# A change to a kernel

A Trainium2 kernel in raw Bass. Each change is traced through the code before it is run; then its result is given, and at the end why.

## The inputs

From the reference program:

~~~python
D_MODEL = 1024
BATCH = 1
SEQ = 512
DEPTH = 1
CHUNK = 64
EPS = 1e-6
SSD_WIDTH = D_MODEL // 2
SSD_HEAD_DIM = 64
SSD_HEADS = SSD_WIDTH // SSD_HEAD_DIM
SSD_GROUPS = 2
SSD_HEADS_PER_GROUP = SSD_HEADS // SSD_GROUPS
SSD_STATE = 128
CONV_WIDTH = 4
SSD_CONV_CH = SSD_WIDTH + 2 * SSD_GROUPS * SSD_STATE
DIFF_WIDTH = D_MODEL - SSD_WIDTH
DIFF_HEADS = 4
DIFF_VDIM = DIFF_WIDTH // DIFF_HEADS
DIFF_QKDIM = DIFF_VDIM // 2
ROPE_DIM = DIFF_QKDIM // 4
ROPE_THETA = 500000.0
Q_BLOCK = 128
QK_COLS = DIFF_HEADS * 2 * DIFF_QKDIM
SPLITS = (SSD_WIDTH,
          SSD_WIDTH + SSD_CONV_CH,
          SSD_WIDTH + SSD_CONV_CH + SSD_HEADS,
          SSD_WIDTH + SSD_CONV_CH + SSD_HEADS + QK_COLS,
          SSD_WIDTH + SSD_CONV_CH + SSD_HEADS + 2 * QK_COLS)
IN_COLS = SPLITS[-1] + DIFF_WIDTH
MIX_WIDTH = SSD_WIDTH + DIFF_WIDTH
PEER_HEADS = 8
N_KEYS = 128
N_EXPERTS = N_KEYS * N_KEYS
PEER_KEY_DIM = 256
PEER_HALF = PEER_KEY_DIM // 2
PEER_TOPK = 16
def setup_inputs(seed: int = 0) -> dict:
    key = jax.random.key(seed)
    ks = jax.random.split(key, 24)
    f32 = jnp.float32
    nrm = lambda k, shape, sc: jax.random.normal(k, shape, f32) * sc
    L = DEPTH
    dt0 = jnp.exp(jax.random.uniform(ks[5], (L, SSD_HEADS), f32) * (math.log(0.1) - math.log(0.001)) + math.log(0.001))
    return {
        'x': nrm(ks[0], (BATCH, SEQ, D_MODEL), 1.0),
        'mix_norm_w': 1.0 + nrm(ks[1], (L, D_MODEL), 0.05),
        'w_in': nrm(ks[2], (L, D_MODEL, IN_COLS), D_MODEL ** -0.5),
        'conv_w': nrm(ks[3], (L, CONV_WIDTH, SSD_CONV_CH), CONV_WIDTH ** -0.5),
        'conv_b': nrm(ks[4], (L, SSD_CONV_CH), 0.02),
        'dt_bias': dt0 + jnp.log(-jnp.expm1(-dt0)),
        'a_log': jnp.log(jax.random.uniform(ks[6], (L, SSD_HEADS), f32, 1.0, 16.0)),
        'd_skip': 1.0 + nrm(ks[7], (L, SSD_HEADS), 0.1),
        'ssd_norm_w': 1.0 + nrm(ks[8], (L, SSD_WIDTH), 0.05),
        'q_norm_w': 1.0 + nrm(ks[9], (L, DIFF_QKDIM), 0.05),
        'k_norm_w': 1.0 + nrm(ks[10], (L, DIFF_QKDIM), 0.05),
        'lambda_q1': nrm(ks[11], (L, DIFF_QKDIM), 0.1),
        'lambda_k1': nrm(ks[12], (L, DIFF_QKDIM), 0.1),
        'lambda_q2': nrm(ks[13], (L, DIFF_QKDIM), 0.1),
        'lambda_k2': nrm(ks[14], (L, DIFF_QKDIM), 0.1),
        'subln_w': 1.0 + nrm(ks[15], (L, DIFF_VDIM), 0.05),
        'w_out': nrm(ks[16], (L, MIX_WIDTH, D_MODEL), MIX_WIDTH ** -0.5),
        'ffn_norm_w': 1.0 + nrm(ks[17], (L, D_MODEL), 0.05),
        'peer_w_q': nrm(ks[18], (L, D_MODEL, PEER_HEADS * PEER_KEY_DIM), D_MODEL ** -0.5),
        'peer_sub_keys': nrm(ks[19], (L, PEER_HEADS, 2, N_KEYS, PEER_HALF), PEER_HALF ** -0.5),
        'peer_u': nrm(ks[20], (L, N_EXPERTS, D_MODEL), D_MODEL ** -0.5),
        'peer_v': nrm(ks[21], (L, N_EXPERTS, D_MODEL), 0.5),
    }
def setup_inputs(seed=0):
    import zlib
    import numpy as np
    out = dict(_drawn_inputs(seed))
    spreads = {}
    factors = {}
    for name, (base, spread) in spreads.items():
        noise = np.random.default_rng([zlib.crc32(name.encode()), seed]).standard_normal(out[name].shape)
        drawn = base * np.exp(spread * noise) if base else spread * noise
        out[name] = __import__('jax').numpy.asarray(drawn.astype(out[name].dtype))
    for name, factor in factors.items():
        out[name] = (out[name] * factor).astype(out[name].dtype)
    return out
~~~

## The kernel

This version passes the check below. Parts that the changes do not touch are left out, as marked.

~~~python
import math
import numpy as np
import concourse.bass as bass
from concourse import mybir
from contextlib import ExitStack
F32 = mybir.dt.float32
I32 = mybir.dt.int32
U32 = mybir.dt.uint32
BF16 = mybir.dt.bfloat16
ALU = mybir.AluOpType
ACT = mybir.ActivationFunctionType
AXX = mybir.AxisListType.X
P = 128
SEQ, DM = 512, 1024
NB = SEQ // P
KC = DM // P
HALF = 512
SSDW, HD, NH, NG, NST = 512, 64, 8, 2, 128
HPG = NH // NG
STRIP = 32
# ... lines 21 to 26 left out
PH, TOPK, NKEY, NEXP = 8, 16, 128, 128 * 128
NSLOT = PH * TOPK
NEG = -3.0e38
NHALFW = 4
RING = 5
LAG = 44
MORE = 8
HB = NB // 2
HT = HB * P
UNIT = 2 * TOPK
NUNIT = HB * NSLOT // UNIT
# ... lines 38 to 43 stand in the diff
IN_TILES = (COL_XBC, COL_XBC + 512, COL_Z, COL_Q, COL_K, COL_V)
R_DTB, R_ALOG, R_D, R_QN, R_KN, R_L = 0, 8, 16, 24, 88, 152
NROW = R_L + 4 * 64
C_ID, C_IOTA, C_TRI, C_COS, C_SIN = 0, 128, 256, 384, 384 + NB * RD
NCONST = C_SIN + NB * RD
V_MIX, V_SSD, V_SUB, V_CW, V_CB = 0, 8, 12, 13, 13 + CB * CONVW
# ... lines 50 to 56 stand in the diff
def bc(ap, axis, n):
    a = ap.unsqueeze(axis)
    shape = list(a.shape)
    shape[axis] = n
    return a.broadcast_to(shape)
# ... lines 62 to 79 left out
def work_order():
    on = lambda names, b: [(n, b) for n in names.split()]
    many = lambda name, first, end: [(name, i) for i in range(first, end)]
    stream = row_stream()
    place = [0]
    def rows(m):
        out = []
        while place[0] < len(stream) and (m or stream[place[0]][0] not in ("ru", "rv")):
            item = stream[place[0]]
            m -= item[0] in ("ru", "rv")
# ... lines 90 to 96 stand in the diff
    o += on("S1 M", 1) + on("qs q1", 0) + on("k", 1) + on("S2", 1) + on("q2", 0) + on("ks k1", 0) + on("v", 0) + on("S3", 1)
    o += on("k2", 0) + on("v", 1) + many("qt", 0, 4)
    def attention(first, end, after, between):
        out = on("A", first) + on("A", first + 1) + between[:1] + on("c", first) + between[1:]
        for i in range(first, end):
# ... lines 102 to 140 left out
    after = {i: many("x", 9 + i, min(10 + i, 16)) for i in range(8)}
# ... lines 142 to 155 left out
    first, second, sums, keys, columns = pick(1)
    between = {9: [first], 10: [second, sums], 11: [keys], 12: [columns] + rows(1)}
    after = {}
    for i in range(8, 16):
        after[i] = many("W", i + 1, min(i + 2, 16)) + (between[i] if i in between else rows({8: 3, 13: 1, 14: 3, 15: 0}[i]))
    after[15] = on("T", 2)
# ... lines 162 to 164 left out
    o += many("W", 16, 20) + many("K", 8, 10) + pick(2) + rows(7) + many("W", 20, 24) + many("K", 10, 12)
    o += rows(12) + many("W", 24, 28) + many("K", 12, 14) + pick(3) + rows(9) + many("W", 28, 32) + on("gl", 0) + many("K", 14, 16)
    def cost(item):
        kind, n = item
        if kind == "yc":
# ... lines 170 to 181 stand in the diff
        work += on("y", n) + rows(2) + on("yc", n) + rows(1)
# ... lines 183 to 194 stand in the diff
    o += work[w:]
    g = 0
    for k, j in enumerate(range(FIRSTJ, NKEY)):
        if 0 < g < NGRP - 1:
            o += on("oh", g + 1)
        o += rows(1)
        if k >= 3:
            o += [("gm", n) for n in range(max(0, g - 3), g) if ("gm", n) not in o]
        o += on("gl", j) + on("og", g)
        g += 1
# ... lines 205 to 211 stand in the diff
    for n in range(LATE + 1, NUNIT):
        first, second, sums, keys, columns = pick(n)
        o += rows(14) + [first] + rows(14) + [second] + rows(6) + [sums] + rows(6) + [keys] + rows(6) + [columns] + rows(18)
    o += rows(NSLOT * 2 * HB) + many("fin", 0, 2)
    return o
def block_program(nc, x, x_t, w_in, w_dt, w_out, w_q, keys_t, u, u_t, v, rows, ffn_w, cols, consts, out, away, x_kept):
    ctx = ExitStack()
    with ctx:
        def sb(name, shape, dt=F32):
            return ctx.enter_context(nc.sbuf_tensor(name, shape, dt))
        def sem(name):
            return ctx.enter_context(nc.semaphore(name))
        X = sb("X", [P, NB, DM])
        Y = sb("Y", [P, NB, DM])
        T8 = sb("T8", [P, 2, KC, HT])
        BIG = sb("BIG", [P, NKEY * HT])
        place = [0]
# ... lines 229 to 235 left out
        XBC = part(CB * (HT + CONVW - 1), "XBC").rearrange("p (c n) -> p c n", c=CB)
# ... lines 237 to 245 left out
        QT = part(DH * HT, "QT").rearrange("p (h n) -> p h n", h=DH)
# ... lines 247 to 261 left out
        place[0] = FREEJ * HT
# ... lines 263 to 267 left out
        SCR = BIG[:, place[0]:]
        SCRJ = place[0] // HT
        HBUF = BIG[:, :].rearrange("p (j t) -> p j t", t=HT)
        ISELS = SCR[:, 1152:1664].rearrange("p (b j k) -> p b j k", b=HB, j=2)
        CONST = sb("CONST", [P, 2 * P])
        COLS = sb("COLS", [P, NCOLP])
        IDENT = CONST[:, C_ID:C_ID + P]
        IOTA = CONST[:, C_IOTA:C_IOTA + NKEY]
        TRI = TRIC[:, 0:P]
        COS, SIN = TRIC[:, P:P + NB * RD], TRIC[:, P + NB * RD:P + 2 * NB * RD]
        SS = sb("SS", [P, 8 * NB])
        DT = sb("DT", [P, NB, NH])
        DTS = sb("DTS", [P, 6, NB * NH])
        DA = sb("DA", [P, NB, NH])
        ACS = sb("ACS", [P, NB, 2 * NH])
        EACS = sb("EACS", [P, NB, NH])
# ... lines 284 to 289 stand in the diff
        NMX = sb("NMX", [P, 2, 2])
        SUMS = sb("SUMS", [P, DH * NB, 2])
        RS = sb("RS", [P, 3, DH])
        NSQ = sb("NSQ", [P, NB, NG + DH])
# ... lines 294 to 298 left out
        SQT = Q2F[:, 0:KC * HT].rearrange("p (c n) -> p c n", n=HT)
        WC = sb("WC", [P, 8])
        G = sb("G", [P, NB, NSLOT])
        IDX = sb("IDX", [P, HB, NSLOT], I32)
# ... lines 303 to 308 stand in the diff
            nh = 4 if kind == 2 else 2
            m, place = (KT3[:, :, :].rearrange("p a n -> p (a n)") if kind == 1 else SCR[:, 0:1152]), [0]
            def part(n):
                place[0] += n
# ... lines 313 to 325 left out
        ONEHOT = X[:, HB:NB, :].rearrange("p q (a i k) -> p q a i k", a=2, i=NTOK)
        STREAM = [T8[:, 0, 0:4, :].rearrange("p c n -> p (c n)"), T8[:, 0, 4:8, :].rearrange("p c n -> p (c n)"),
                  Y[:, HB, :], Y[:, HB + 1, :]]
        NS = len(STREAM)
        def u_place(j):
# ... lines 331 to 336 stand in the diff
        ld_t_upper, w_first, ld_t_first = sem("ld_t_upper"), sem("w_first"), sem("ld_t_first")
        ld_id, ld_par, ld_fw, ld_keys, ones_set = (sem(n) for n in ("ld_id", "ld_par", "ld_fw", "ld_keys", "ones_set"))
        w_full = [sem(f"w_full{i}") for i in range(NHALFW)]
        sq_done, rs_half, rs_done, y_ready, t_full, t_done = (sem(n) for n in (
            "sq_done", "rs_half", "rs_done", "y_ready", "t_full", "t_done"))
        proj_full, proj_free, fill_full, fill_done, conv_done, xc_done, halo_done = (sem(n) for n in (
            "proj_full", "proj_free", "fill_full", "fill_done", "conv_done", "xc_done", "halo_done"))
        dt_step, dt_act, da_ready = sem("dt_step"), sem("dt_act"), sem("da_ready")
        dab_ready, ssd_in, ssd_in_free, seg_full, seg_ready, seg_exp = (sem(n) for n in (
            "dab_ready", "ssd_in", "ssd_in_free", "seg_full", "seg_ready", "seg_exp"))
        m_ready, xdt_ready, y_full, yoff_full, st_full, y_free, st_ready, y_sq = (sem(n) for n in (
            "m_ready", "xdt_ready", "y_full", "yoff_full", "st_full", "y_free", "st_ready", "y_sq"))
        qk_ready, qk_sq = sem("qk_ready"), sem("qk_sq")
        ut_full, ut_done = sem("ut_full"), sem("ut_done")
        sc_full, mx_ready, exp_done, at_ready, att_full, att_done, pv_full, o_sq = (sem(n) for n in (
            "sc_full", "mx_ready", "exp_done", "at_ready", "att_full", "att_done", "pv_full", "o_sq"))
        yrs_half, yrs_done = sem("yrs_half"), sem("yrs_done")
        res_full, res_free = sem("res_full"), sem("res_free")
        q2_full, q2_done, ks_full, ks_done = (sem(n) for n in ("q2_full", "q2_done", "ks_full", "ks_done"))
        chosen, g_raw, g_exp, idx_ready = (sem(n) for n in ("chosen", "g_raw", "g_exp", "idx_ready"))
        ld_upper = sem("ld_upper")
        t_late, dense_keys, n_half, f_half = sem("t_late"), sem("dense_keys"), sem("n_half"), sem("f_half")
        used, h_ready, gelu_done = sem("used"), sem("h_ready"), sem("gelu_done")
        row_in = [sem(f"row_in{i}") for i in range(RING + MORE)]
        sel_ready, selt_full, selt_done = sem("sel_ready"), sem("selt_full"), sem("selt_done")
        oh_i, oh_abs, oh_ja, gb_full, gm_done, gc_done, gw_done = (sem(n) for n in (
            "oh_i", "oh_abs", "oh_ja", "gb_full", "gm_done", "gc_done", "gw_done"))
        u_in, v_in = [sem(f"u_in{i}") for i in range(NS)], [sem(f"v_in{i}") for i in range(NS)]
# ... lines 365 to 370 stand in the diff
        JOB = {s: n for s, n in nth(("x", "dt", "acs", "z", "q", "k", "v", "qt")).items()}
        fills = [s for s in JOB if s[0] == "x" and s[1] >= CB]
# ... lines 373 to 383 stand in the diff
                done[1] += 1
        WEIGHED = {j: n for n, j in enumerate(j for j in range(NKEY) if KW[j])}
        COPIED = {g: n for n, g in enumerate(g for g in range(NGRP) if JS[g] < NKEY)}
        kind_of = lambda n: 2 if n >= NUNIT else int(n >= LATE)
        CHOSEN = nth(("r",))
        EXPS = nth(("e",))
# ... lines 390 to 396 stand in the diff
            def opened(step, name, at, guard, end):
                first = RING + at // DM if name == "XBC" else rows_until(step) + in_use[name] + 1
                return first_of[name] + at, first, guard, end
            tile = lambda name, at: ("gl", min(FIRSTJ, (first_of[name] + at) // HT - 1))
# ... lines 401 to 412 left out
        def ring_places():
            free, found, count, last_in = list(range(RING)), [], [0] * (RING + MORE), {}
            left, now, opened = [list(sp) for sp in SPACES], [None] * MORE, {}
            for s, step in enumerate(ROWSEQ):
# ... lines 417 to 428 left out
                at = now[k - RING][0] if k >= RING else None
# ... lines 430 to 434 left out
        PLACES = ring_places()
        CLOSED = {}
# ... lines 437 to 441 left out
        def row_place(s):
            k, _, _, at, _ = PLACES[s]
            return UV[:, k, :] if k < RING else BIG[:, at:at + DM]
# ... lines 445 to 473 left out
        def _(sp):
# ... lines 475 to 557 left out
        def _(pe):
# ... lines 559 to 564 left out
            def transpose_block(kind, b):
                for c in range(2):
# ... lines 567 to 572 left out
                    if T_BANK(kind, b):
                        pe.wait_ge(exp_done, 16 * (b // 2 + 1))
                        bank = PS[T_BANK(kind, b) + c]
                    elif (kind, b, c) == (1, 2, 0):
                        pe.wait_ge(y_ready, y_count(1, 2))
                        bank = PS[2]
                    elif kind == 1:
                        bank = bank_01(0 if b == 2 else c, *turned(b)[c])
                    else:
                        bank = bank_01(c, ut_done, 2 * b + c + 1)
# ... lines 583 to 626 left out
            def x_weights(n, cb, c):
                at = c * (HALF // 2) + cb % 2 * P
# ... lines 629 to 718 left out
            def values(i):
                b, h = i // DH, i % DH
                pe.wait_ge(att_done, i + 1)
                if i % 8 == 0:
                    pe.wait_ge(y_free, 6 * (i // 8 + 1))
                elif h == 0 and v_bank(b) == 2:
                    pe.wait_ge(y_ready, y_count(1, b - 1))
                elif h == 0:
                    bank_01(1, y_ready, y_count(1, b))
                for kb in range(b + 1):
                    last = nc.tensor.matmul(PS[v_bank(b)][:, h * P:(h + 1) * P], AT[:, kb * P:(kb + 1) * P],
                                            V[:, kb, h * P:(h + 1) * P], start=(kb == 0), stop=(kb == b))
                last.then_inc(pv_full, 1)
            wo_at = [0, 0]
            for step, i in ORDER:
# ... lines 734 to 746 left out
                elif step == "dt" and i == 0:
                    pe.wait_ge(ld_par, 48)
                    bank = next_bank()
# ... lines 750 to 760 left out
                elif step == "dt":
                    pe.wait_ge(proj_free, drained("dt", 0))
                    bank = next_bank()
# ... lines 764 to 767 left out
                elif step == "acs":
                    pe.wait_ge(da_ready, 1)
                    bank = next_bank()
# ... lines 771 to 785 left out
                elif step == "qt":
                    half, src, b = i // 4, (Q, K)[(i // 2 + i // 4) % 2], i % 2
                    pe.wait_ge(qk_ready, i + 1)
                    bank = next_bank()
# ... lines 790 to 814 left out
                elif step == "K":
# ... lines 816 to 820 left out
                    bank = bank_01(i % 2, ks_done, i + 1)
                    for k in range(4):
                        hj = 4 * c + k
                        pe.wait_ge(q2_done, 2 * PH * half + hj + 1)
# ... lines 825 to 828 left out
                elif step == "gl":
# ... lines 830 to 834 left out
                    pe.wait_ge(u_in[i % NS], 16 * (i // NS + 1))
                    if i >= 4:
                        pe.wait_ge(ge_done, i - 3)
                        if KW[i - 4]:
# ... lines 839 to 847 stand in the diff
                        last = nc.tensor.transpose(PS[4 + 3 * i][:, a * P:(a + 1) * P], src, IDENT)
                    last.then_inc(selt_full, 1)
                elif step == "og":
                    pe.wait_ge(oh_i, i + 1)
                    pe.wait_ge(oh_ja, i + 1)
                    if i in (0, 3):
                        pe.wait_ge(selt_done, 4 if i else 2)
                    if i >= 4:
                        pe.wait_ge(gm_done, i - 3)
                        if i - 4 in COPIED:
                            pe.wait_ge(gc_done, COPIED[i - 4] + 1)
                    bank = PS[4 + i % 4][:, :].rearrange("p (j t) -> p j t", t=NTOK)
                    for k in range(NTOK):
                        last = nc.tensor.matmul(bank[:, :, k], ONEHOT[:, i % 2, 0, k, :], ONEHOT[:, i % 2, 1, k, :],
# ... lines 862 to 871 left out
            pe.wait_ge(gm_done, NGRP - 2)
            pe.wait_ge(gc_done, sum(g < NGRP - 2 for g in COPIED))
# ... lines 874 to 876 left out
            pe.wait_ge(gm_done, NGRP)
            pe.wait_ge(gc_done, len(COPIED))
            for j in range(3):
                v_products(j, 1).then_inc(vd_full, 1)
            pe.wait_ge(ge_done, NKEY)
# ... lines 882 to 895 left out
        def _(act):
# ... lines 897 to 909 left out
            for b in (2, 3):
                act.wait_ge(ld_x[b], 16)
                nc.scalar.activation(Y[:, b, :], X[:, b, :], ACT.Square, accum_out=SS[:, b:b + 1]).then_inc(sq_done, 1)
# ... lines 913 to 921 left out
            for step, i in ORDER:
# ... lines 923 to 997 left out
                elif step == "qt":
                    half, dst, b = i // 4, (QT, KT)[(i // 2 + i // 4) % 2], i % 2
                    at = (b if dst is QT else 2 * half + b) * P
# ... lines 1001 to 1010 left out
                elif step == "A" and i < 2 * DH or step == "E":
# ... lines 1012 to 1015 left out
                    for j in range(2):
                        nc.scalar.activation(PP[:, i % 2, j, 0:P * (b + 1)], PS[4 + 2 * (i % 2) + j][:, 0:P * (b + 1)],
                                             ACT.Exp, bias=NMX[:, i % 2, j:j + 1],
                                             accum_out=SUMS[:, i, j:j + 1]).then_inc(exp_done, 1)
# ... lines 1020 to 1026 left out
                elif step == "nq":
                    act.wait_ge(pv_full, DH * (i + 1))
                    for h in range(DH):
                        nc.scalar.activation(TMP[:, 1, h * P:(h + 1) * P], PS[v_bank(i)][:, h * P:(h + 1) * P], ACT.Square,
                                             accum_out=NSQ[:, i, NG + h:NG + h + 1]).then_inc(o_sq, 1)
# ... lines 1032 to 1047 left out
                elif step == "Q":
                    act.wait_ge(res_free, RES[("R1", i)] + 1)
                    act.wait_ge(t_full, t_count(i) + 2)
                    nc.scalar.activation(Y[:, i, :], X[:, i, :], ACT.Square,
                                         accum_out=SS[:, i:i + 1]).then_inc(sq_done, 1)
# ... lines 1053 to 1074 left out
                elif step == "W":
# ... lines 1076 to 1080 left out
                    nc.scalar.activation(Q2[:, q_at(i // (2 * PH), i % (2 * PH)), :], PS[w_bank(i)][:, 0:HT], ACT.Copy).then_inc(q2_done, 1)
# ... lines 1082 to 1090 left out
                elif step == "hg":
                    act.wait_ge(h_ready, i + 1)
                    nc.scalar.activation(HG[:, i % 2, :], HG[:, i % 2, :], ACT.Gelu).then_inc(gelu_done, 1)
                elif step == "gl":
                    act.wait_ge(hd_full, i + 1)
                    n, bank = KW[i], PS[(i + 2) % 4]
                    if i < FIRSTJ and i in CLOSED:
# ... lines 1098 to 1106 stand in the diff
                        act.wait_ge(sc_away, 16)
                        act.wait_ge(idx_ready, LATE)
                        act.wait_ge(selt_done, 2 * HB)
                        act.wait_ge(used, CLOSED[FIRSTJ] + 1)
                    act.wait_ge(gm_done, i + 1)
                    nc.scalar.activation(HBUF[:, JS[i]:NKEY, i * NTOK:(i + 1) * NTOK],
                                         PS[4 + i % 4].rearrange("p (j t) -> p j t", t=NTOK)[:, JS[i]:NKEY, :],
                                         ACT.Copy).then_inc(gc_done, 1)
# ... lines 1115 to 1120 stand in the diff
                    nc.scalar.activation(KT3[:, 3, i * P:(i + 1) * P], PS[4 + 3 * i][:, 2 * P:3 * P], ACT.Copy,
                                         scale=-1.0).then_inc(selt_done, 1)
                elif step == "oh":
# ... lines 1124 to 1129 stand in the diff
                        t = i * NTOK + k
                        nc.scalar.activation(ONEHOT[:, i % 2, 1, k, :], IOTA, ACT.Abs, bias=KT3[:, 1, t:t + 1],
                                             scale=-1.0).then_inc(oh_abs, 1)
                    for k in range(ACT_FROM[i % 2], NTOK):
                        t = i * NTOK + k
# ... lines 1135 to 1138 left out
            for n in range(2):
                act.wait_ge(out_ready, 3 + n)
                part = slice(n * HALF, (n + 1) * HALF)
                nc.scalar.dma_start(out[(NB - 1) * P:NB * P, part], X[:, NB - 1, part]).then_inc(stored, 16)
        @block.vector
        def _(dve):
            seq = [0]
            def link(ins):
                seq[0] += 1
                ins.then_inc(dve_seq, 1)
                dve.wait_ge(dve_seq, seq[0])
            tt, ts, stt = nc.vector.tensor_tensor, nc.vector.tensor_scalar, nc.vector.scalar_tensor_tensor
# ... lines 1151 to 1153 left out
            def evacuate_transposes(b):
                dve.wait_ge(t_full, t_count(b) + 1)
                src = PS[2 if b == 2 else T_BANK(1, b)][:, :].rearrange("p (i n) -> p i n", n=P)
                tt(T8[:, b // 2, 0:4, b % 2 * P:(b % 2 + 1) * P], src, bc(WC[:, 0:4], 2, P), ALU.mult).then_inc(t_done, 1)
# ... lines 1158 to 1168 left out
            tt(SQT[:, 0:2, :], SQT[:, 0:2, :], SQT[:, 2:4, :], ALU.add).then_inc(sq_v, 1)
            for half in range(2):
                if half == 0:
                    dve.wait_ge(scale_full, 1)
                    inverse_mean(NORM0, PS[0][:, 0:HT], DM).then_inc(rs_half, 1)
# ... lines 1174 to 1180 left out
                if half:
                    for b in range(2):
                        ts(DIAG[:, b, :], IDENT, SS[:, 2 + b:3 + b], None, ALU.mult).then_inc(diag_ready, 1)
# ... lines 1184 to 1323 left out
            def choose(b, h):
                n = b * (PH // 2) + h // 2
                _, _, TOPV, _, TOPS, _, TOPI, _, _ = pick_space(kind_of(n))
# ... lines 1327 to 1333 left out
            def choose_sums(b, h):
                n = b * (PH // 2) + h // 2
                _, CAND, TOPV, _, TOPS, POS, _, _, _ = pick_space(kind_of(n))
                nh = TOPS.shape[1]
                h0 = h % nh
                if h0 == 0:
                    dve.wait_ge(chosen, CHOSEN[("r", b * PH + h + nh - 1)] + 1)
# ... lines 1341 to 1346 left out
            def choice_space(n):
                b, q = n // 4, n % 4
                TABLE, _, _, ISELU, TOPS, POS, TOPI, PAB, VAL = pick_space(kind_of(n))
# ... lines 1350 to 1354 left out
            def rows_of_choice(n):
                b, q, nh, to, isel, table, TOPS, POS, TOPI, PAB, VAL = choice_space(n)
# ... lines 1357 to 1371 left out
            def columns_of_choice(n):
                b, q, nh, to, isel, table, TOPS, POS, TOPI, PAB, VAL = choice_space(n)
# ... lines 1374 to 1381 left out
                else:
                    link(last)
                    stt(IDX[:, b, q * UNIT:(q + 1) * UNIT], isel[:, 1, :], float(NKEY), isel[:, 0, :],
                        ALU.mult, ALU.add).then_inc(idx_ready, 1)
# ... lines 1386 to 1390 left out
            def onehots(g):
                if g >= 2:
                    dve.wait_ge(gb_full, g - 1)
                if g % (NGRP // HB) == 0:
# ... lines 1395 to 1406 stand in the diff
                    convolve(i)
                elif step == "hl":
                    dve.wait_ge(conv_done, CB)
                    nc.vector.tensor_copy(XBC[:, :, 0:CONVW - 1], XBC[:, :, HT:HT + CONVW - 1]).then_inc(halo_done, 1)
                    dve.wait_ge(halo_done, 1)
                elif step == "ea":
                    dve.wait_ge(proj_free, drained("acs", 0))
                    tt(DTE[:, :, :], ACS[:, :, NH:2 * NH], ACS[:, :, 0:NH], ALU.subtract).then_inc(dt_step, 1)
# ... lines 1415 to 1432 left out
                elif step == "A":
# ... lines 1434 to 1441 left out
                    nc.vector.reduce_max(NMX[:, i % 2, :], maps[:, :, 0:P * (b + 1)], AXX, negate=True).then_inc(mx_ready, 1)
                    dve.wait_ge(mx_ready, i + 1)
                elif step == "c":
# ... lines 1445 to 1448 left out
                    stt(PP[:, i % 2, 0, 0:n], PP[:, i % 2, 1, 0:n], RS[:, 2, 0:1], PP[:, i % 2, 0, 0:n],
                        ALU.mult, ALU.add).then_inc(at_ready, 1)
# ... lines 1451 to 1468 left out
                elif step in ("R0", "R1"):
# ... lines 1470 to 1474 left out
                    tt(xb, xb, PS[RES[(step, i)] % 2][:, :], ALU.add).then_inc(res_free, 1)
# ... lines 1476 to 1491 left out
                    rows_of_choice(i)
                elif step == "yc":
                    columns_of_choice(i)
                elif step == "ws":
# ... lines 1496 to 1501 stand in the diff
                    row = row_place(s)
                    dve.wait_ge(row_in[k], 16 * fill)
                    if step == "ru":
                        acc = H[:, n % 2, i % UNIT:i % UNIT + 1]
                        stt(row, row, 1.0, Y[:, n // 4, :], ALU.mult, ALU.mult, accum_out=acc).then_inc(used, 1)
                    else:
                        xb = X[:, n // 4, :]
                        if i:
                            dve.wait_ge(used, ROWSEQ[("rv", i - 1)] + 1)
                        stt(xb, row, HG[:, n % 2, i % UNIT:i % UNIT + 1], xb, ALU.mult, ALU.add).then_inc(used, 1)
                elif step == "H":
                    dve.wait_ge(used, ROWSEQ[("ru", (i + 1) * UNIT - 1)] + 1)
                    nc.vector.tensor_copy(HG[:, i % 2, :], H[:, i % 2, :]).then_inc(h_ready, 1)
# ... lines 1515 to 1519 left out
                    link(tt(HG[:, i % 2, :], g, HG[:, i % 2, :], ALU.mult))
                elif step == "oh":
                    onehots(i)
                elif step == "gm":
# ... lines 1524 to 1531 stand in the diff
                elif step == "fin":
                    dve.wait_ge(x_back, 16)
                    for n in range(2):
                        dve.wait_ge(acc_full, 2 * i + n + 1)
                        xb = X[:, HB + i, n * HALF:(n + 1) * HALF]
                        tt(xb, xb, PS[4 + 2 * i + n][:, :], ALU.add).then_inc(out_ready, 1)
        @block.gpsimd
        def _(pool):
            ROWS_IN_ORDER = list(ROWSEQ)
            def fetch(s):
# ... lines 1542 to 1555 stand in the diff
    import concourse.bacc as bacc
    from concourse.bass_utils import run_bass_kernel_spmd as run
    f = {k: np.asarray(a) for k, a in inputs.items()}
    vec = lambda name: f[name].reshape(-1)
    rows = np.concatenate([vec(n) for n in ("dt_bias", "a_log", "d_skip", "q_norm_w", "k_norm_w",
                                            "lambda_q1", "lambda_k1", "lambda_q2", "lambda_k2")])
    cols = np.concatenate([
# ... lines 1563 to 1569 stand in the diff
    consts = np.concatenate([np.eye(P, dtype=np.float32),
                             np.broadcast_to(np.arange(NKEY, dtype=np.float32), (P, NKEY)),
                             np.triu(np.ones((P, P), np.float32)), table(np.cos(ang)), table(np.sin(ang))], axis=1)
    by_tile = lambda a, starts: np.stack([a[:, c:c + HALF].reshape(2, 4, P, HALF).transpose(0, 2, 1, 3).reshape(2, P, 4 * HALF)
                                          for c in starts])
# ... lines 1575 to 1595 left out
~~~

## The check

Each version is built for the chip and then run in the instruction-level simulator with its race detector on. The run must end, and the outputs must be finite and agree with the reference within bounds. A version can fail by a data race, a semaphore race, a deadlock, NaN or inf, wrong values, a read of memory that it has not written, or a refusal by the build. The simulator fills memory that was never written with NaN and refuses most reads of bytes that still belong to an earlier tile.

## Change 1, to the kernel above

~~~diff
--- before.py
+++ after.py
@@ -38,6 +38,9 @@
 NTOK = 4
 NGRP = HT // NTOK
 FIRSTJ = 64
+EXTRA = P // PH
+FEW = HT - EXTRA
+FEWG = FEW // NTOK
 LATE = 5
 ACT_FROM = 0, 0
 COL_Z, COL_XBC, COL_DT, COL_Q, COL_K, COL_V = 0, 512, 1536, 1544, 2056, 2568
@@ -50,7 +53,9 @@
 V_FIRST = V_CB + CB
 V_FFN = V_FIRST + TOPK
 V_SUM = V_FFN + KC
-NCOLP = V_SUM + NH
+V_HEAD = V_SUM + NH
+V_TOKEN = V_HEAD + PH
+NCOLP = V_TOKEN + EXTRA
 COVER = (0, 2, 16), (2, 4, 8), (4, 8, 4), (8, 16, 2)
 NCAND = sum((end - first) * n for first, end, n in COVER)
 FIRST_OF = [sum((min(a, end) - first) * n for first, end, n in COVER if first < a) for a in range(TOPK)]
@@ -90,7 +95,11 @@
             out.append(item)
             place[0] += 1
         return out
-    place_of_row = lambda: sum(kind in ("ru", "rv") for kind, _ in stream[:place[0]])
+    extra_left = many("eu", 0, EXTRA)
+    def extra(m):
+        out = extra_left[:m]
+        del extra_left[:m]
+        return out
     o = many("x", 0, 4) + on("dt", 0) + many("x", 4, 5) + on("dt", 1) + many("cv", 0, 1) + many("x", 5, 6)
     o += many("cv", 1, 2) + many("x", 6, 7) + many("cv", 2, 4) + many("x", 7, 8) + on("acs", 0) + many("cv", 4, 8) + on("hl ea", 0)
     o += on("z", 0) + on("z", 1) + on("D S1 M", 0) + on("q", 0) + on("q", 1) + on("S2", 0) + on("k", 0) + on("S3", 0) + on("D", 1)
@@ -170,12 +179,12 @@
             return 4.5 if n >= NUNIT else 2.5
         if kind == "y":
             return 2.5 if n >= NUNIT else 1.9
-        return {"r": 3.0, "t": 3.2, "ru": 1.22, "rv": 1.25, "H": 0.2, "w": 0.6, "ws": 1.0, "oh": 1.0}.get(kind, 0.0)
+        return {"r": 3.0, "t": 3.2, "ru": 1.22, "rv": 1.25, "H": 0.2, "xi": 0.5, "w": 0.6, "ws": 1.0, "oh": 1.0}.get(kind, 0.0)
     work = []
     for n in (9, 11, 13, 15):
         h = 4 * (n // 2)
         for q, item in enumerate(many("r", h, h + 4)):
-            work += [item] + rows(3 - (n >= 13))
+            work += [item] + rows(3)
             if (n, q) == (13, 1):
                 work += on("ws", 2)
         work += on("t", h) + rows(2) + on("t", h + 2) + rows(2)
@@ -183,12 +192,13 @@
         if n in (11, 15):
             work += on("e", n)
     first, second, sums, keys, columns = pick(4)
-    work += [first] + on("sel", 0) + rows(9) + on("oh", 0) + [second] + rows(3) + on("oh", 1) + [sums, keys, columns]
+    work += on("xi", 0) + rows(1) + [first] + on("xi", 1) + on("sel", 0) + rows(9) + on("oh", 0) + [second] + rows(3) + on("oh", 1) + [sums, keys, columns]
     work += rows(1) + on("ws", 3)
     spent, w = 0.0, 0
     for j in range(FIRSTJ):
         o += on("gl", j) if j else []
-        while w < len(work) and spent < 3.44 * (j + 1):
+        o += on("ye", (j - 4) // 2) if j in (4, 6) else []
+        while w < len(work) and spent < 3.36 * (j + 1):
             o.append(work[w])
             spent += cost(work[w])
             w += 1
@@ -205,7 +215,10 @@
         if k == 2:
             o += on("sel", 1)
         o += on("gw", j - 1)
-        o += rows(1 + (k % 4 == 0))
+        o += rows(1 + (k % 4 == 0) - (k % 6 == 5))
+        o += extra(1) if k % 3 == 0 and k >= 3 else []
+        if k in (52, 54, 56):
+            o += on("eh", (k - 52) // 2)
     o += on("gm", NGRP - 1) + on("gw", NKEY - 1)
     first, second, sums, keys, columns = pick(LATE)
     o += rows(2) + [first] + rows(2) + [second] + rows(1) + [sums] + rows(1) + [keys] + rows(1) + [columns]
@@ -284,6 +297,12 @@
         DTE = sb("DTE", [P, NB, NH])
         CD = sb("CD", [P, NB, NH])
         AH = sb("AH", [P, NH])
+        OF_HEAD, OF_TOKEN = COLS[:, V_HEAD:V_HEAD + PH], COLS[:, V_TOKEN:V_TOKEN + EXTRA]
+        EIDX = DA[:, :, :].rearrange("p b h -> p (b h)")[:, 0:TOPK].bitcast(I32)
+        EIDXF = CD[:, :, :].rearrange("p b h -> p (b h)")[:, 0:TOPK]
+        EH = DT[:, :, :].rearrange("p b h -> p (b h)")[:, 0:TOPK]
+        EHM = DTS[:, 0:4, :].rearrange("p m n -> p (m n)").rearrange("p (h k) -> p h k", k=TOPK)
+        EHT = ACS[:, :, :].rearrange("p b n -> p (b n)")[:, 0:EXTRA]
         UV = sb("UV", [P, RING, DM])
         SMALL = sb("SMALL", [P, 64])
         MX = sb("MX", [P, 2, 2])
@@ -303,6 +322,7 @@
         H = sb("H", [P, 2, UNIT])
         HG = sb("HG", [P, 2, UNIT])
         KT3 = sb("KT3", [P, 4, HT])
+        EALL, EOWN, ETOK = KT3[:, 0, P:2 * P], KT3[:, 1, P:2 * P], KT3[:, 2, P:2 * P]
         SQ = KT3[:, :, :].rearrange("p (b a) n -> p b (a n)", b=2)
         SC_BACK = T8[:, 1].rearrange("p c n -> p (c n)").rearrange("p (a n) -> p a n", a=4)
         def pick_space(kind):
@@ -331,6 +351,7 @@
             return X[:, j, :] if j in (2, 3) else STREAM[j % NS]
         BANKS = ctx.enter_context(nc.psum_tensor("BANKS", [P, 8, HALF], F32))
         PS = [BANKS[:, i, :] for i in range(8)]
+        EY = BANKS[:, 0:4, HT:2 * HT]
         ld_x = [sem(f"ld_x{i}") for i in range(NB)]
         xw_done, sq_v, f_act = sem("xw_done"), sem("sq_v"), sem("f_act")
         ld_t, ld_cols, diag_ready, scale_full = [sem("ld_t0"), sem("ld_t1")], sem("ld_cols"), sem("diag_ready"), sem("scale_full")
@@ -365,6 +386,9 @@
         hd_full, ge_done, vd_full, acc_full = sem("hd_full"), sem("ge_done"), sem("vd_full"), sem("acc_full")
         out_ready, stored, sc_away, sc_back = (sem(n) for n in ("out_ready", "stored", "sc_away", "sc_back"))
         x_away, x_back, masked = sem("x_away"), sem("x_back"), sem("masked")
+        xi_in, xi_full, ex_ready, ye_full = (sem(n) for n in ("xi_in", "xi_full", "ex_ready", "ye_full"))
+        ey_in = sem("ey_in")
+        eh_gelu, eh_in, eh_full, eh_done = (sem(n) for n in ("eh_gelu", "eh_in", "eh_full", "eh_done"))
         dve_seq, lam_step, lam_act = sem("dve_seq"), sem("lam_step"), sem("lam_act")
         ORDER = work_order()
         nth = lambda names: {s: i for i, s in enumerate(s for s in ORDER if s[0] in names)}
@@ -373,11 +397,11 @@
         JOB = {s: n for n, s in enumerate(s for s in JOB if s not in fills)}
         NORMS, TURNS, ROOTS = nth(("N", "F")), nth(("T",)), nth(("q1", "k1", "N"))
         SQUARES, RES = nth(("qs", "ks")), nth(("R0", "R1"))
-        ROWSEQ = nth(("ru", "rv"))
+        ROWSEQ = nth(("ru", "rv", "eu"))
         KW, JS, done = {}, {}, [0, 0]
         for step, i in ORDER:
             if step == "gl":
-                KW[i] = NTOK * done[1]
+                KW[i] = min(NTOK * done[1], FEW)
                 done[0] += 1
             elif step == "gm":
                 JS[i] = done[0]
@@ -390,7 +414,7 @@
         DENSE = {t: m for m, t in enumerate(t for t in ORDER if t[0] == "y" and t[1] >= NUNIT)}
         RAW = {n: m for m, n in enumerate(n for step, n in ORDER if step == "y" and ("e", n) in EXPS)}
         POS = {s: i for i, s in enumerate(ORDER)}
-        rows_until = lambda step: sum(s[0] in ("ru", "rv") for s in ORDER[:POS[step]])
+        rows_until = lambda step: sum(s[0] in ("ru", "rv", "eu") for s in ORDER[:POS[step]])
         FIRST_V = rows_until(("gm", NGRP - 1))
         def spaces():
             in_use = {"K": RING + 3, "ST": RING + 3, "QT": RING + 4, "SEG": RING + 5, "PP": RING + 5, "V": RING + 6}
@@ -839,9 +863,23 @@
                             pe.wait_ge(gw_done, WEIGHED[i - 4] + 1)
                     ub = u_place(i).rearrange("p (c i) -> p c i", i=NKEY)
                     for c in range(KC):
-                        last = nc.tensor.matmul(PS[(i + 2) % 4][:, 0:HT], ub[:, c, :], T8[:, 1, c, :],
+                        last = nc.tensor.matmul(PS[(i + 2) % 4][:, 0:FEW], ub[:, c, :], T8[:, 1, c, 0:FEW],
                                                 start=(c == 0), stop=(c == KC - 1))
                     last.then_inc(hd_full, 1)
+                elif step == "ye" and i == 1:
+                    pe.wait_ge(ey_in, 1)
+                    for c in range(KC):
+                        last = nc.tensor.matmul(EY[:, c // 2, c % 2 * P:(c % 2 + 1) * P], X[:, HB, c * P:(c + 1) * P], IDENT,
+                                                start=True, stop=True)
+                    last.then_inc(ye_full, 1)
+                elif step == "xi" and i == 0:
+                    pe.wait_ge(xi_in, 2)
+                    nc.tensor.matmul(PS[5][:, 0:P], ETOK, EALL, start=True, stop=True)\
+                        .then_inc(xi_full, 1)
+                elif step == "eh" and i == 1:
+                    pe.wait_ge(eh_in, 1)
+                    nc.tensor.matmul(PS[0][:, HT:HT + EXTRA], EHM[:, :, :].rearrange("p h k -> p (h k)"), OF_TOKEN,
+                                     start=True, stop=True).then_inc(eh_full, 1)
                 elif step == "sel":
                     pe.wait_ge(sel_ready, i + 1)
                     for a, src in enumerate((ISELS[:, i, 1, :], ISELS[:, i, 0, :], G[:, HB + i, :])):
@@ -1098,9 +1136,18 @@
                         act.wait_ge(used, CLOSED[i] + 1)
                     if n:
                         last = nc.scalar.activation(bank[:, 0:n], bank[:, 0:n], ACT.Gelu)
-                    if n < HT:
-                        last = nc.scalar.activation(HBUF[:, i, n:HT], bank[:, n:HT], ACT.Gelu)
+                    if n < FEW:
+                        last = nc.scalar.activation(HBUF[:, i, n:FEW], bank[:, n:FEW], ACT.Gelu)
                     last.then_inc(ge_done, 1)
+                elif step == "ye" and i == 0:
+                    nc.scalar.activation(X[:, HB, :].rearrange("p (c t h) -> p c t h", t=EXTRA, h=PH),
+                                         bc(T8[:, 1, :, FEW:HT], 3, PH), ACT.Copy).then_inc(ey_in, 1)
+                elif step == "eh" and i == 0:
+                    act.wait_ge(used, ROWSEQ[("eu", EXTRA - 1)] + 1)
+                    nc.scalar.activation(EH, EH, ACT.Gelu).then_inc(eh_gelu, 1)
+                elif step == "eh" and i == 2:
+                    act.wait_ge(eh_full, 1)
+                    nc.scalar.activation(EHT, PS[0][:, HT:HT + EXTRA], ACT.Copy).then_inc(eh_done, 1)
                 elif step == "gm" and JS[i] < NKEY:
                     if i == 0:
                         act.wait_ge(chosen, 2 * PH + 2 * LATE)
@@ -1115,6 +1162,8 @@
                 elif step == "sel":
                     act.wait_ge(selt_full, i + 1)
                     act.wait_ge(dense_keys, len(DENSE))
+                    if i:
+                        act.wait_ge(ex_ready, 1)
                     nc.scalar.activation(KT3[:, 0:3, i * P:(i + 1) * P],
                                          PS[4 + 3 * i][:, 0:3 * P].rearrange("p (a n) -> p a n", a=3), ACT.Copy)\
                         .then_inc(selt_done, 1)
@@ -1124,6 +1173,7 @@
                     if i == 0:
                         act.wait_ge(selt_done, 2)
                         act.wait_ge(x_away, 16)
+                        act.wait_ge(ye_full, 1)
                     elif i >= 2:
                         act.wait_ge(gb_full, i - 1)
                     for k in range(ACT_FROM[i % 2], NTOK):
@@ -1395,12 +1445,30 @@
                     dve.wait_ge(selt_done, 4 if g else 2)
                 if g == 0:
                     dve.wait_ge(x_away, 16)
+                    dve.wait_ge(ye_full, 1)
                 t0 = g * NTOK
                 for k in range(ACT_FROM[g % 2]):
                     ts(ONEHOT[:, g % 2, 1, k, :], IOTA, KT3[:, 1, t0 + k:t0 + k + 1], KT3[:, 2, t0 + k:t0 + k + 1],
                        ALU.is_equal, ALU.mult)
+                if g >= FEWG:
+                    dve.wait_ge(eh_done, 1)
+                    for t in range(t0, t0 + NTOK):
+                        last = ts(ONEHOT[:, g % 2, 0, t - t0, :], IOTA, KT3[:, 0, t:t + 1], EHT[:, t - FEW:t - FEW + 1],
+                                  ALU.is_equal, ALU.mult)
+                    last.then_inc(oh_i, 1)
+                    return
                 tt(ONEHOT[:, g % 2, 0, :, :], bc(IOTA, 1, NTOK), bc(KT3[:, 0, t0:t0 + NTOK], 2, NKEY),
                    ALU.is_equal).then_inc(oh_i, 1)
+            def extra_rows(first):
+                if first:
+                    nc.vector.tensor_copy(ETOK.rearrange("p (t h) -> p t h", h=PH), bc(IDENT[:, P - EXTRA:P], 2, PH))                        .then_inc(xi_in, 1)
+                    stt(EALL, ISELS[:, 1, 1, :], float(NKEY), ISELS[:, 1, 0, :], ALU.mult, ALU.add).then_inc(xi_in, 1)
+                    return
+                dve.wait_ge(xi_full, 1)
+                link(tt(EOWN.rearrange("p (k h) -> p k h", h=PH), PS[5][:, 0:P].rearrange("p (h k) -> p k h", k=TOPK),
+                        bc(OF_HEAD, 1, TOPK), ALU.mult))
+                link(nc.vector.reduce_sum(EIDXF, EOWN.rearrange("p (k h) -> p k h", h=PH), AXX))
+                nc.vector.tensor_copy(EIDX, EIDXF).then_inc(ex_ready, 1)
             for step, i in ORDER:
                 b = i // DH
                 if step == "cv":
@@ -1496,6 +1564,19 @@
                     dve.wait_ge(g_exp, EXPS[("e", 4 * i + 3)] + 1)
                     softmax_of(G[:, i, :], PH, 8).then_inc(sel_ready, 1)
                     dve.wait_ge(sel_ready, i - HB + 1)
+                elif step == "xi":
+                    extra_rows(i == 0)
+                elif step == "eh" and i == 1:
+                    dve.wait_ge(eh_gelu, 1)
+                    tt(EHM, bc(EH, 1, PH), bc(OF_HEAD, 2, TOPK), ALU.mult).then_inc(eh_in, 1)
+                elif step == "eu":
+                    s = ROWSEQ[(step, i)]
+                    k, fill = PLACES[s][0:2]
+                    row = row_place(s).rearrange("p (b n) -> p b n", b=4)
+                    if i == 0:
+                        dve.wait_ge(ye_full, 1)
+                    dve.wait_ge(row_in[k], 16 * fill)
+                    stt(row, row, 1.0, EY, ALU.mult, ALU.mult, accum_out=EH[:, i:i + 1]).then_inc(used, 1)
                 elif step in ("ru", "rv"):
                     s, n = ROWSEQ[(step, i)], i // UNIT
                     k, fill = PLACES[s][0:2]
@@ -1524,8 +1605,11 @@
                     dve.wait_ge(gb_full, i + 1)
                     dve.wait_ge(ge_done, JS[i])
                     hb = HBUF[:, 0:JS[i], i * NTOK:(i + 1) * NTOK]
-                    tt(hb, hb, PS[4 + i % 4].rearrange("p (j t) -> p j t", t=NTOK)[:, 0:JS[i], :], ALU.mult)\
-                        .then_inc(gm_done, 1)
+                    weights = PS[4 + i % 4].rearrange("p (j t) -> p j t", t=NTOK)[:, 0:JS[i], :]
+                    if i < FEWG:
+                        tt(hb, hb, weights, ALU.mult).then_inc(gm_done, 1)
+                    else:
+                        nc.vector.tensor_copy(hb, weights).then_inc(gm_done, 1)
                 elif step == "gw" and KW[i]:
                     dve.wait_ge(ge_done, i + 1)
                     tt(HBUF[:, i, 0:KW[i]], HBUF[:, i, 0:KW[i]], PS[(i + 2) % 4][:, 0:KW[i]], ALU.mult).then_inc(gw_done, 1)
@@ -1542,14 +1626,17 @@
                 kind, i = ROWS_IN_ORDER[s]
                 if kind == "ru" and i % UNIT == 0:
                     pool.wait_ge(idx_ready, i // UNIT + 1)
+                if kind == "eu" and i == 0:
+                    pool.wait_ge(ex_ready, 1)
                 b, c = i // NSLOT, i % NSLOT
                 k, fill, last_user, _, guard = PLACES[s]
+                at = EIDX[:, i:i + 1] if kind == "eu" else IDX[:, b, c:c + 1]
                 if last_user is not None:
                     pool.wait_ge(used, last_user + 1)
                 if guard:
                     pool.wait_ge(*guard)
-                pool.indirect_dma_start(row_place(s), None, u if kind == "ru" else v,
-                                        bass.IndirectOffsetOnAxis(IDX[:, b, c:c + 1], 0)).then_inc(row_in[k], 16)
+                pool.indirect_dma_start(row_place(s), None, v if kind == "rv" else u,
+                                        bass.IndirectOffsetOnAxis(at, 0)).then_inc(row_in[k], 16)
             for s in range(len(ROWSEQ)):
                 fetch(s)
 def kernel(**inputs):
@@ -1563,7 +1650,8 @@
         vec("mix_norm_w").reshape(8, P).T, vec("ssd_norm_w").reshape(4, P).T, vec("subln_w").reshape(1, P).T,
         f["conv_w"][0].T.reshape(CB, P, CONVW).transpose(1, 0, 2).reshape(P, CB * CONVW),
         vec("conv_b").reshape(CB, P).T, np.broadcast_to(np.array(FIRST_OF, np.float32), (P, TOPK)),
-        vec("ffn_norm_w").reshape(KC, P).T, np.tile(np.eye(STRIP, NH, dtype=np.float32), (P // STRIP, 1))], axis=1)
+        vec("ffn_norm_w").reshape(KC, P).T, np.tile(np.eye(STRIP, NH, dtype=np.float32), (P // STRIP, 1)),
+        np.tile(np.eye(PH, dtype=np.float32), (EXTRA, 1)), np.repeat(np.eye(EXTRA, dtype=np.float32), PH, axis=0)], axis=1)
     inv = np.power(np.float32(500000.0), -np.arange(0, 16, 2, dtype=np.float32) / np.float32(16))
     ang = np.arange(SEQ, dtype=np.float32)[:, None] * inv[None, :].astype(np.float32)
     table = lambda t: t.astype(np.float32).reshape(NB, P, RD).transpose(1, 0, 2).reshape(P, NB * RD)
~~~

### Trace

1. Hunks in order.
- Constants: EXTRA=16, FEW=240, FEWG=60. NCOLP grows by 8+16 columns.
- `work_order`: `extra`, the steps `xi`, `ye`, `eh`, `eu`, and new row counts and costs.
- Aliases: EIDX on DA, EIDXF on CD, EH on DT, EHM on DTS, EHT on ACS; EALL/EOWN/ETOK on KT3 columns 128:256; EY on banks 0..3, columns 256:512.
- Semaphores xi_in, xi_full, ex_ready, ye_full, ey_in, eh_gelu, eh_in, eh_full, eh_done.
- ROWSEQ, `rows_until` and KW take in `eu` and the cap of 240.
- TensorE: `gl` over 240 columns; `ye` 1, `xi` 0, `eh` 1.
- ScalarE: `gl` to FEW; `ye` 0, `eh` 0 and 2; waits in `sel` and `oh`.
- VectorE: `onehots` for g>=60, `extra_rows`, `eh` 1, `eu`, `gm`.
- GpSimd: `fetch` with EIDX. Host: the extra columns.

2. Shapes of the tables. `np.tile(np.eye(PH),(EXTRA,1))` is [128,8] and `np.repeat(np.eye(EXTRA),PH,axis=0)` is [128,16]. They follow V_SUM's 8 columns in the same order as V_HEAD and V_TOKEN. COLS grows by 96 bytes per partition. The widths agree.

3. Do the aliases fit? DA, CD and DT hold 32 elements, and 16 are used. DTS[:,0:4] is 128, viewed as 8x16. ACS is 64, and 16 are used. EIDX is an int32 view of 4-byte data. Their old contents belong to the SSD scan, hundreds of chained steps earlier.

4. Index arithmetic. ETOK takes IDENT columns 112:128 repeated 8 times, so ETOK.T @ EALL puts token 112+t's row of 128 indices on partition 8t+h. The mask OF_HEAD and the sum over h leave slot h*16+k in column k. Block 3's tokens 112..127 are half-tokens 240..255, which is FEW:HT. The values match.

5. `xi` ordering. TensorE waits `xi_in, 2`; VectorE waits `xi_full, 1`; ScalarE's `sel` 1 waits `ex_ready, 1` before overwriting KT3[:,0:3,128:256]. Bank 5 is next written by `og` 1, which needs `oh_i` 2. VectorE issues that after `link` has waited on the read of PS[5]. This region is ordered.

6. Does `xi` 0 read ISELS too early on VectorE? `yc` 15 writes ISELS; then come `rows(1)`, `e` 15 and `xi` 0. The Trainium skill's Vector page says the pipeline flush does not make a same-engine read-after-write safe. Whether `columns_of_choice` ends with its own wait for dense units lies in the left-out lines 1374 to 1381, so this stays undecided.

7. `ye` 0 writes X[:,2,:], which is also `u_place(2)`. At j=4 ScalarE has just passed `hd_full` 5, so `gl` 2 has finished its read. ONEHOT lies on X[:,2:4], and both first users now wait `ye_full, 1`. The broadcast input is [P,8,16,8], three free dimensions, matching "(c t h)". The reuse of X is covered.

8. Accumulate flags. Each `ye` matmul has start=True and clears a whole bank's bits. The `gl` groups around it in TensorE order are complete, and the bits are cleared but not the data, so no sum is lost.

9. What runs beside the `ye` 1 matmuls? They follow `gl` 6 and write banks 0,0,1,1,2,2,3,3. The waits passed are `ge_done, 3` from `gl` 6 (i-3) and `ey_in, 1`. ScalarE issues `ey_in` after the Gelu of `gl` 4. Next on ScalarE are the Gelus of `gl` 5, reading PS[(5+2)%4]=PS[3], and of `gl` 6, reading PS[0]. No printed wait makes TensorE hold until `ge_done` 6 or 7. So TensorE can write columns 256:512 of banks 0 and 3 while ScalarE reads columns 0:240 of the same banks. The columns are disjoint, but does that help?

10. The Trainium skill's PSUM page says that two different engines on one bank and quadrant at once raise a collision, disjoint columns included, and that the guard must be per bank. The old code keeps to this. For `gm`, VectorE multiplies `[:, 0:JS[i], :]` while ScalarE copies `[:, JS[i]:NKEY, :]` into disjoint HBUF rows, yet ScalarE still runs `act.wait_ge(gm_done, i + 1)`. On the printed data that wait separates the bank.

11. `eu` is broader. Each `stt(row, row, 1.0, EY, ...)` reads 256 columns in all four banks 0..3. Its waits are `ye_full, 1`, set once around j=6, and `row_in[k]`, a DMA count. Take k=3: j = 67, with `gw` 66 before it on VectorE. `gw` 66 has waited `ge_done, 67`, while `gl` 67 lands in PS[(67+2)%4]=PS[1]. Beside `u_in` for its stream, TensorE's `gl` i waits only `ge_done, i-3` and, if weighted, the `gw` of i-4. With `gw` 66 done, `gl` 67..70 may all be issued as their streams arrive, writing banks 1,2,3,0. ScalarE meanwhile reads and writes those banks in its Gelus. Nothing keeps either engine out while VectorE reads EY.

12. A middle and the last trip. k=24 gives j=88 and k=48 gives j=112, the sixteenth extra row. Both have the same waits and four busy banks. Sixteen such reads occur inside a dense stream, so overlap is expected, not just conceivable.

13. `eh`. EH is complete when ScalarE passes `used` for `eu` 15 (k=48, before k=52). EHM then goes through `eh_gelu`, `eh_in`, `eh_full` and `eh_done`. TensorE's write of PS[0][:,256:272] comes after all EY reads, but it again shares bank 0 with a possible Gelu on ScalarE. EHT's partition is h*16+k, the same slot order as KT3.

14. `onehots` for g>=60 is first called at k=59, after `eh` 2 at k=56. The scalars KT3 and EHT are both fp32. `gm` for i>=60 copies weights already times the hidden value. KW capped at 240 keeps `gw` and the Gelu off columns 240:256. Values come out right.

15. GpSimd. `eu` 0 waits `ex_ready, 1`, and later ones follow in order. `used` counts include `eu` through ROWSEQ and `rows_until`. No wait cycle is seen: VectorE's `xi` 1 needs only TensorE's `xi` 0, earlier in the order.

16. Ranking. Arithmetic, aliases and hand-offs hold. The fault met first is `ye` 1 in banks that ScalarE may still be reading, followed by sixteen EY reads across all four `gl` banks with nothing against TensorE or ScalarE. The ISELS read, if unwaited, would fall in the same class. The forecast is a race by PSUM bank conflict; a pass is left only if such bank sharing with disjoint columns goes unreported.

Verdict before the run: it fails with a data race (chance of passing: 30 in 100).

### Result

The version failed with a data race.

~~~text
PsumBankConflict: PSUM bank conflict (core 0): PE WRITE(BANKS) and the earlier Activation READ(BANKS) both use PSUM bank 3, partitions 0-31, and nothing orders them: the earlier instruction is Activation instruction #334 and engine PE is only synchronized with Activation instructions through #333.
Prior Instruction I-5296 : ACT Activation wait:S[hd_full]>=6 out=[dt.float32@BIG_set+1280:[[32768, 128], [1, 240]]] in=[dt.float32@BANKS_set+1536:[[4096, 128], [1, 240]], 0, 1, 0] func=ActivationFunctionType.Gelu  update:S[ge_done]++1
Current Instruction I-2221 :  PE Matmult out=[dt.float32@BANKS_set+1792:[[4096, 128], [1, 128]]] in=[dt.float32@CONST_set:[[256, 128], [1, 128]], dt.float32@X_set+2816:[[4096, 128], [1, 128]]] start_tensor_calc=True stop_tensor_calc=True tile_size=(128, 128) tile_position=(0, 0) 
~~~

## Trying a fix

Step 9 found it: the message's PE write at BANKS+1792 is `ye` 1 in bank 3, against Activation #334, the Gelu of `gl` 5 behind `hd_full` 6. Steps 11 and 13 name the same slip at `eu` and `eh`; step 6's read gets a wait.

~~~diff
--- before.py
+++ after.py
@@ -203,5 +203,5 @@
             spent += cost(work[w])
             w += 1
-    o += work[w:]
+    o += work[w:] + on("ye", 2)
     g = 0
     for k, j in enumerate(range(FIRSTJ, NKEY)):
@@ -218,6 +218,6 @@
         o += rows(1 + (k % 4 == 0) - (k % 6 == 5))
         o += extra(1) if k % 3 == 0 and k >= 3 else []
-        if k in (52, 54, 56):
-            o += on("eh", (k - 52) // 2)
+        if k in (52, 54):
+            o += on("eh", 0) if k == 52 else many("eh", 1, 3)
     o += on("gm", NGRP - 1) + on("gw", NKEY - 1)
     first, second, sums, keys, columns = pick(LATE)
@@ -352,5 +352,6 @@
         BANKS = ctx.enter_context(nc.psum_tensor("BANKS", [P, 8, HALF], F32))
         PS = [BANKS[:, i, :] for i in range(8)]
-        EY = BANKS[:, 0:4, HT:2 * HT]
+        EY = BANKS[:, 6:8, :]
+        EKEPT = HBUF[:, 0:FIRSTJ, FEW:HT]
         ld_x = [sem(f"ld_x{i}") for i in range(NB)]
         xw_done, sq_v, f_act = sem("xw_done"), sem("sq_v"), sem("f_act")
@@ -388,5 +389,5 @@
         x_away, x_back, masked = sem("x_away"), sem("x_back"), sem("masked")
         xi_in, xi_full, ex_ready, ye_full = (sem(n) for n in ("xi_in", "xi_full", "ex_ready", "ye_full"))
-        ey_in = sem("ey_in")
+        ey_in, ey_kept = sem("ey_in"), sem("ey_kept")
         eh_gelu, eh_in, eh_full, eh_done = (sem(n) for n in ("eh_gelu", "eh_in", "eh_full", "eh_done"))
         dve_seq, lam_step, lam_act = sem("dve_seq"), sem("lam_step"), sem("lam_act")
@@ -862,4 +863,6 @@
                         if KW[i - 4]:
                             pe.wait_ge(gw_done, WEIGHED[i - 4] + 1)
+                    if i == FIRSTJ + 55:
+                        pe.wait_ge(eh_done, 1)
                     ub = u_place(i).rearrange("p (c i) -> p c i", i=NKEY)
                     for c in range(KC):
@@ -870,5 +873,5 @@
                     pe.wait_ge(ey_in, 1)
                     for c in range(KC):
-                        last = nc.tensor.matmul(EY[:, c // 2, c % 2 * P:(c % 2 + 1) * P], X[:, HB, c * P:(c + 1) * P], IDENT,
+                        last = nc.tensor.matmul(EY[:, c // 4, c % 4 * P:(c % 4 + 1) * P], X[:, HB, c * P:(c + 1) * P], IDENT,
                                                 start=True, stop=True)
                     last.then_inc(ye_full, 1)
@@ -879,5 +882,7 @@
                 elif step == "eh" and i == 1:
                     pe.wait_ge(eh_in, 1)
-                    nc.tensor.matmul(PS[0][:, HT:HT + EXTRA], EHM[:, :, :].rearrange("p h k -> p (h k)"), OF_TOKEN,
+                    pe.wait_ge(ge_done, FIRSTJ + 52)
+                    pe.wait_ge(gw_done, WEIGHED[FIRSTJ + 51] + 1)
+                    nc.tensor.matmul(PS[1][:, HT:HT + EXTRA], EHM[:, :, :].rearrange("p h k -> p (h k)"), OF_TOKEN,
                                      start=True, stop=True).then_inc(eh_full, 1)
                 elif step == "sel":
@@ -891,4 +896,6 @@
                     if i in (0, 3):
                         pe.wait_ge(selt_done, 4 if i else 2)
+                    if i == 2:
+                        pe.wait_ge(ey_kept, 1)
                     if i >= 4:
                         pe.wait_ge(gm_done, i - 3)
@@ -1143,4 +1150,8 @@
                     nc.scalar.activation(X[:, HB, :].rearrange("p (c t h) -> p c t h", t=EXTRA, h=PH),
                                          bc(T8[:, 1, :, FEW:HT], 3, PH), ACT.Copy).then_inc(ey_in, 1)
+                elif step == "ye" and i == 2:
+                    act.wait_ge(ye_full, 1)
+                    nc.scalar.activation(EKEPT.rearrange("p (b j) t -> p b j t", b=2),
+                                         EY.rearrange("p b (j t) -> p b j t", t=EXTRA), ACT.Copy).then_inc(ey_kept, 1)
                 elif step == "eh" and i == 0:
                     act.wait_ge(used, ROWSEQ[("eu", EXTRA - 1)] + 1)
@@ -1148,5 +1159,5 @@
                 elif step == "eh" and i == 2:
                     act.wait_ge(eh_full, 1)
-                    nc.scalar.activation(EHT, PS[0][:, HT:HT + EXTRA], ACT.Copy).then_inc(eh_done, 1)
+                    nc.scalar.activation(EHT, PS[1][:, HT:HT + EXTRA], ACT.Copy).then_inc(eh_done, 1)
                 elif step == "gm" and JS[i] < NKEY:
                     if i == 0:
@@ -1463,4 +1474,5 @@
                 if first:
                     nc.vector.tensor_copy(ETOK.rearrange("p (t h) -> p t h", h=PH), bc(IDENT[:, P - EXTRA:P], 2, PH))                        .then_inc(xi_in, 1)
+                    dve.wait_ge(xi_in, 1)
                     stt(EALL, ISELS[:, 1, 1, :], float(NKEY), ISELS[:, 1, 0, :], ALU.mult, ALU.add).then_inc(xi_in, 1)
                     return
@@ -1573,9 +1585,9 @@
                     s = ROWSEQ[(step, i)]
                     k, fill = PLACES[s][0:2]
-                    row = row_place(s).rearrange("p (b n) -> p b n", b=4)
+                    row = row_place(s).rearrange("p (b n) -> p b n", n=EXTRA)
                     if i == 0:
-                        dve.wait_ge(ye_full, 1)
+                        dve.wait_ge(ey_kept, 1)
                     dve.wait_ge(row_in[k], 16 * fill)
-                    stt(row, row, 1.0, EY, ALU.mult, ALU.mult, accum_out=EH[:, i:i + 1]).then_inc(used, 1)
+                    stt(row, row, 1.0, EKEPT, ALU.mult, ALU.mult, accum_out=EH[:, i:i + 1]).then_inc(used, 1)
                 elif step in ("ru", "rv"):
                     s, n = ROWSEQ[(step, i)], i // UNIT
~~~

`ye` moves to banks 6 and 7; after `gl` 63 its 1024 values go to 64 tiles' 16 unused HBUF columns, before `og` 2. `eu` then reads SBUF, and `eh` borrows bank 1 between `gl` 115 and `gl` 119. Risks: an older reader of banks 6 and 7 in left-out lines, the three-dimensional accumulation of `stt`, and hazards that the first stop hid. The ordering recounts cleanly, so a pass is somewhat likelier than not. Chance of passing: 66 in 100.

The patched version passed the check.

The pass confirms that the patched lines raise no conflict and give right values; it was not run on a chip. The patch cures the fault. The added wait `dve.wait_ge(xi_in, 1)` is not proven needed. The patch also adds one ScalarE copy and holds `og` 2 for `ey_kept`, TensorE's `eh` 1 for `gl` 115's Gelu and `gw` 115, and `gl` 119 for `eh_done`. That banks 6 and 7 were free at `ye` 1 rested on left-out lines, as the forecast said.

## Why change 1 failed

The rule comes from the PSUM page and the message: different engines conflict on one bank and quadrant, even at disjoint columns. Before the change, bank 3's next writer after `gl` 5 was `gl` 9, which waits `ge_done` 6. A chip is at risk whenever the two overlap: that page measured PSUM_COLLISION and wrong reads for TensorE writes against ScalarE reads. On this kernel that is not run.

The trace in hindsight. The forecast was right. Step 9 decided it, naming the Gelu of `gl` 5 in PS[3] and the `ge_done, 3` wait.

Step 11 is false twice. "`gw` 66 has waited `ge_done, 67`": KW[66] is 0, so that step is skipped; `gm` 0 makes the wait, with JS[0] = 67. "`gl` 67..70 may all be issued": `gl` 70 stands behind `og` 5, whose `oh_i` 6 comes after the first `eu`, so 67..69, banks 1, 2, 3.

Step 12, "four busy banks", is false: three, by the same order.

The reads of EY in PSUM of step 11 are absent from the patched version, where `eu` reads EKEPT in HBUF. The bank 0 write of step 13 is now in bank 1, behind waits for `gl` 115's Gelu and `gw` 115. The run of change 1 stopped before either, so no run tested these two conflicts. Step 6 rested on left-out lines; the patched version adds a wait there, so its question stays undecided. Step 3's lifetime claim quoted no line.

To carry over. When a change puts new data in unused columns of PSUM banks that a running pipeline cycles through, list every access by another engine to the same banks and quadrants and find the waits that order each one before or after the new access, because disjoint columns in one bank and quadrant still collide.
